# A change to a kernel

A Trainium2 kernel in raw Bass for eight cores. Each change is traced through the code before it is run; then its result is given, and at the end why.

## The inputs

From the reference program:

~~~python
D_MODEL = 4096
BATCH = 2
SEQ = 4096
DEPTH = 1
CHUNK = 64
Q_BLOCK = 128
D_MIX = D_MODEL
D_CONV = D_MIX // 2
CONV_WIDTH = 3
N_HEADS = 16
V_HEAD_DIM = 128
D_ATTN = N_HEADS * V_HEAD_DIM
QK_NOPE_DIM = 128
ROPE_DIM = 64
QK_HEAD_DIM = QK_NOPE_DIM + ROPE_DIM
Q_LORA = 1024
KV_LORA = 512
ROPE_THETA = 10000.0
NORM_EPS = 1e-6
ATTN_SCALE = QK_HEAD_DIM ** -0.5
PROJ_SIZES = (D_CONV, D_CONV, D_CONV, D_CONV, Q_LORA, KV_LORA, ROPE_DIM, D_ATTN)
D_IN_PROJ = sum(PROJ_SIZES)
PROJ_SPLITS = tuple(int(v) for v in np.cumsum(PROJ_SIZES)[:-1])
kernel_name = "hymba_shortconv_mla_hybrid_block"
def setup_inputs(seed: int = 0) -> dict:
    key = jax.random.key(seed)
    ks = jax.random.split(key, 12)
    nrm = jax.random.normal
    return {
        "x": nrm(ks[0], (BATCH, SEQ, D_MODEL), jnp.float32),
        "g_in": 1.0 + 0.02 * nrm(ks[1], (DEPTH, D_MODEL), jnp.float32),
        "w_in": nrm(ks[2], (DEPTH, D_MODEL, D_IN_PROJ), jnp.float32) * D_MODEL ** -0.5,
        "conv_w": nrm(ks[3], (DEPTH, CONV_WIDTH, D_CONV), jnp.float32) * CONV_WIDTH ** -0.5,
        "q_norm_g": 1.0 + 0.02 * nrm(ks[4], (DEPTH, Q_LORA), jnp.float32),
        "w_uq": nrm(ks[5], (DEPTH, Q_LORA, N_HEADS * QK_HEAD_DIM), jnp.float32) * Q_LORA ** -0.5,
        "kv_norm_g": 1.0 + 0.02 * nrm(ks[6], (DEPTH, KV_LORA), jnp.float32),
        "w_ukv": nrm(ks[7], (DEPTH, KV_LORA, N_HEADS * (QK_NOPE_DIM + V_HEAD_DIM)), jnp.float32) * KV_LORA ** -0.5,
        "w_out": nrm(ks[8], (DEPTH, D_MIX, D_MODEL), jnp.float32) * D_MIX ** -0.5,
        "g_final": 1.0 + 0.02 * nrm(ks[9], (D_MODEL,), jnp.float32),
    }
~~~

## The kernel

This version passes the check below. Parts that the changes do not touch are left out, as marked.

~~~python
import contextlib
import numpy as np
import concourse.bass as bass
import concourse.mybir as mybir
from concourse.bass_utils import run_bass_kernel_spmd
F32 = mybir.dt.float32
F32R = mybir.dt.float32r
BF16 = mybir.dt.bfloat16
AF = mybir.ActivationFunctionType
ALU = mybir.AluOpType
AX = mybir.AxisListType
NCORES = 8
D = 4096
S = 4096
EPS = 1e-6
ATTN_SCALE = 192 ** -0.5
KB = 1024
SB0 = 16640
Z_END = 207 * KB + 512
# ... lines 20 to 23 left out
NXB = 3
NWC = 16
NOA = 8
PLAN = (
    (0, 1232, (360, 360, 512)),
    (1232, 1072, (280, 280, 512)),
    (2304, 944, (432, 512)),
    (3248, 848, (464, 384)),
)
NMAX = max(p[1] for p in PLAN)
NAMAX = max(p[1] - p[2][-1] for p in PLAN)
NBMAX = max(p[2][-1] for p in PLAN)
NMIN = min(p[1] for p in PLAN)
XTMAX = max((p[0] + 127) // 128 for p in PLAN)
PASSES = ((0, 4), (4, 8), (8, 16), (16, 24), (24, 32))
NP = len(PASSES)
X_AT = {at: (4 + 2 * i, 6 + 2 * i)
        for i, at in enumerate((5, 8, 14, 16, 18, 20, 28, 30, 32, 34, 40, 42, 44, 46))}
KG_OF_B = (4, 5, 6, 7, 0, 1, 2, 3)
class Count:
    final = False
    def __init__(self, sem, step):
        self.sem = sem
        self.step = step
        self.n = 0
        self.at = {}
    def __call__(self, *names):
        self.n += self.step
        for name in names:
            if name is not None:
                self.at[name if isinstance(name, tuple) else (name,)] = self.n
        return self.sem, self.step
    def of(self, *name):
        return self.sem, self.at[name] if Count.final else self.at.get(name, 0)
# ... lines 58 to 63 left out
    def wait_ge(self, sem, value):
        if value > self.seen.get(id(sem), 0):
            self.seen[id(sem)] = value
            self.e.wait_ge(sem, value)
# ... lines 68 to 74 left out
class Zone:
    def __init__(self, *spans):
        self.spans = [[(a + 63) // 64 * 64, b] for a, b in spans]
    def take(self, n):
        for s in self.spans:
            if s[0] + n <= s[1]:
                at = s[0]
                s[0] = (at + n + 63) // 64 * 64
                return at
        assert False, (n, self.spans)
    def left(self):
        return [tuple(s) for s in self.spans if s[1] - s[0] >= 64]
def carve(spans, taken):
    for x, y in taken:
        out = []
        for a, b in spans:
            if y <= a or x >= b:
                out.append((a, b))
# ... lines 93 to 96 left out
class Shared:
    def __init__(self, nc, stack):
# ... lines 99 to 102 left out
        self.tiles = {}
        self.psum = stack.enter_context(nc.psum_tensor("ps", [128, 8, 512], F32))
# ... lines 105 to 108 left out
class Core:
    def __init__(self, sh, place):
        self.sh, self.place, self.d, self.psum = sh, place, sh.d, sh.psum
        self.nc = sh.nc
        self.tag = "_" + "abcd"[place]
        self.s0, self.n, self.blocks = PLAN[place]
# ... lines 115 to 119 left out
    def shapes(self):
        s0, n, blocks = self.s0, self.n, self.blocks
        self.e0 = s0 + n
        self.eP = (self.e0 + 127) // 128 * 128
        self.eT = self.eP // 128
        self.n2 = n + 32
        self.nB = blocks[-1]
        self.nA = n - self.nB
        self.NG = len(blocks)
        self.GA = self.NG - 1
        self.gA = blocks[0]
        self.TB = self.nB // 128
        starts = [sum(blocks[:i]) for i in range(self.NG)]
        self.GRP = [(a, a + w) for a, w in zip(starts, blocks)]
        self.J = 8 // self.NG
        own0 = (s0 + 127) // 128 * 128
        self.ltiles = [("own", t, min(128, self.e0 - t), 32 + t - s0) for t in range(own0, self.e0, 128)]
        self.nown = len(self.ltiles)
        self.ltiles += [("far", t, 128, None) for t in range(0, own0, 128)]
        self.NT = len(self.ltiles)
        self.NM = 8 - self.NG
    def sb(self, name, off, shape, dt=F32, end=Z_END):
        nb_ = int(np.prod(shape)) * (2 if dt == BF16 else 4)
        assert off % 32 == 0 and off + nb_ <= end, (name, off, nb_, end)
        t = self.nc.alloc_sbuf_tensor_at(name + self.tag, [128] + list(shape), dt, offset=SB0 + off)
        self.at[name] = off
        return t
    def common(self, name, off, shape, dt=F32):
        if name not in self.sh.tiles:
            self.sh.tiles[name] = self.nc.alloc_sbuf_tensor_at(name, [128] + list(shape), dt, offset=SB0 + off)
        self.at[name] = off
        return self.sh.tiles[name]
    def zsb(self, zone, name, shape, dt=F32):
        return self.sb(name, zone.take(int(np.prod(shape)) * (2 if dt == BF16 else 4)), shape, dt)
    def place_tiles(self):
        n, n2, eP, eT, nA, nB = self.n, self.n2, self.eP, self.eT, self.nA, self.nB
        sb, zsb, common = self.sb, self.zsb, self.common
        self.at = {}
        Z_RB = 128 + 64 * n2
        Z_R = Z_RB + 8 * n2
        Z_K = Z_R + 28 * KB
        Z_P = Z_K + 3840
        Z_C = Z_END - 10 * eP
# ... lines 163 to 181 left out
        self.CKVN = sb("CKVN", Z_C, [4, eP], BF16)
        self.K2 = sb("K2", Z_C + 8 * eP, [eP], BF16)
# ... lines 184 to 186 left out
        while 4 * KB * (NU - 6) + 2 * KB * (NU - 6) + 4 * n + 600 > pz.left()[0][1] - pz.left()[0][0]:
# ... lines 188 to 217 left out
        far = self.NT > self.nown
# ... lines 219 to 228 left out
        self.CQG = sb("CQG", Z_P + 32 * n, [8, n], BF16)
# ... lines 230 to 245 left out
        self.WQ = [sb("WQ%d" % i, Z_R + (16 + 8 * i) * KB, [8, 256], BF16) for i in range(2)]
        self.WKV = [sb("WKV%d" % i, Z_R + (20 - 20 * i) * KB, [4, 512], BF16) for i in range(2)]
# ... lines 248 to 256 left out
        if ya < Z_RB:
            rest = [(0, ya), (ya_end, Z_R), (wo_end, Z_END)]
        elif ya < Z_C:
            rest = [(0, Z_R), (wo_end, ya), (ya_end, Z_END)]
        else:
            rest = [(0, Z_R), (wo_end, Z_C), (ya_end, Z_END)]
# ... lines 263 to 291 left out
        def one(name, step=1):
# ... lines 293 to 298 left out
        self.T = one("products_done")
        self.V = one("vector_done")
        self.A = one("scalar_done")
# ... lines 302 to 313 left out
        self.wq_in = ring("wq_in", 2)
        self.wkv_in = ring("wkv_in", 2)
# ... lines 316 to 325 left out
    def cut(self, b_, g):
        return self.psum[:, b_, 0:self.blocks[g]]
# ... lines 328 to 330 left out
    def xk(self, kc, g):
        c0, c1 = self.cols(g)
# ... lines 333 to 341 left out
    def plan_squares(self):
        queue, self.sq_at = [], {}
        def push(c):
            queue.extend([("part", c, 0), ("part", c, 1), None, None, None, None, ("add", c, 0), ("add", c, 1), ("add", c, 2)])
        def ease(at, m):
            got = [queue.pop(0) for _ in range(min(m, len(queue)))]
            self.sq_at[at] = [x for x in got if x]
        for p, (k0, k1) in enumerate(PASSES):
# ... lines 350 to 356 left out
            for j in range(self.J, 2 * NF):
                for g in range(self.NG):
                    ease((p, j, g), 1 if p < NP - 1 else 2)
                if p == NP - 1 and j == 7:
                    ease("rest", 99)
# ... lines 362 to 366 left out
    def xtile(self, T):
        kind, tok, wd, col = self.ltiles[T]
        return self.XG[:, :, col:col + wd] if kind == "own" else self.xb[T % NXB][:, :, :]
    def lat_banks(self, T):
        return T % 4, 6 + T % 2
    def plan_attention(self):
        s0, GRP, blocks = self.s0, self.GRP, self.blocks
        per = []
        for g, (a, b) in enumerate(GRP):
            last_t = (s0 + b + 127) // 128
            for i in range(0, last_t, 2):
                ti = []
                for j in range(i, min(i + 2, last_t)):
                    off = max(0, 128 * j - (s0 + a))
                    m1 = min(max(0, 128 * j + 64 - (s0 + a)), b - a)
                    ti.append((j, off, m1))
                per.append((g, ti, i == 0, i + 2 >= last_t))
        self.per = per
        SP_ = self.SP_ = len(per)
        self.NS = NS = 16 * SP_
# ... lines 387 to 389 left out
        for i, x in enumerate(per):
            nx, pv = per[(i + 1) % SP_], per[i - 1]
            ops = 1 if all(t[1] == 0 for t in x[1]) else 2
            need.append(0.84 * width(x) + 200 * ops + 200 * (ops - 1) - (2 * width(nx) + width(pv)) / 2.4)
        rank = sorted(range(SP_), key=lambda i: -need[i])
        def deal(us):
            at = [0] * SP_
            left = len(us)
            while left:
                for i in rank[:left]:
                    at[i] += 1
                left -= min(left, SP_)
            out, k = [], 0
            for i in range(SP_):
                out.append(us[k:k + at[i]])
                k += at[i]
            return out
        def qk_units(h):
            return [("q", h, g, part) for g in range(self.NG) for part in range(2)] + \
# ... lines 409 to 416 stand in the diff
            c = sum(1 for q in per if q[0] == per[(x + 1) % SP_][0])
            return (0, 1, 2, 3, 4) if c > 4 else (0, 1, 1, 2, 3) if c > 3 else (0, 1, 1, 2, 2)
        self.units_at = [[] for _ in range(NS)]
        self.finish_at = [[] for _ in range(NS)]
        self.gb_of, self.block_end = [], []
        banks, nu = [6, 7], 0
        todo, slow, ended = [], [], None
        for x in range(NS):
            h, i = divmod(x, SP_)
            g, ti, first, last = per[i]
            if i == 0:
                todo = [[] for _ in range(SP_)]
                if h < 15:
                    us = qk_units(h + 1)
                    pr = h // 2 + 1
                    if pr < 8:
                        vu = v_units(pr)
                        half = (len(vu) + 1) // 2
                        us += vu[:half] if h % 2 == 0 else vu[half:]
                    todo = deal(us)
            if first:
                self.block_end.append(None)
            gb = len(self.block_end) - 1
            self.gb_of.append(gb)
            for u in todo[i]:
                self.bank_of[u] = banks[nu % len(banks)]
                nu += 1
                self.units_at[x].append(u)
            if h == 14 and i == SP_ - 1:
                banks = [7]
            if ended is not None:
                slow += [(x + q, ended, piece) for piece, q in enumerate(spread(x - 1))]
                ended = None
            while slow and slow[0][0] <= x:
                at, gb_, piece = slow.pop(0)
                self.finish_at[x].append((gb_, piece))
                if piece == 1:
                    self.bank_of["sum", gb_] = banks[nu % len(banks)]
                    nu += 1
            if last:
# ... lines 457 to 462 stand in the diff
            if piece == 1:
                self.bank_of["sum", gb_] = 4 + self.NGB % 2
        self.tail1, self.tail2 = rest[:3], rest[3:]
        self.EB = [(0, 0)]
        fill = [(kg, dt, g) for kg in range(7) for dt, g in self.EB]
        order = sorted(sorted(range(3, SP_), key=lambda i: -need[i])[:len(fill)])
        self.early_at = {}
        for k_, i in enumerate(order):
            self.early_at.setdefault(i, []).append(fill[k_])
        self.early = {x for xs in self.early_at.values() for x in xs}
        self.WCE = max(1, int(NS * 0.85) // 64)
    def step(self, x):
        h, i = divmod(x, self.SP_)
        return (h, i) + tuple(self.per[i])
    def whole(self, ti):
        return len(ti) == 2 and all(t[1] == 0 for t in ti)
    def masked(self, g, ti):
        at = self.s0 + self.GRP[g][0]
        return [(p_, off, m1) for p_, (j, off, m1) in enumerate(ti) if m1 > off or (m1 > 0 and 128 * j >= at)]
# ... lines 482 to 489 left out
    def take(b, *frees):
        for count, name in held.get(b, ()):
            pe.wait_ge(*count.of(*name))
        held[b] = frees
# ... lines 494 to 500 left out
def pe_mm(pe, o, l, r, start, stop):
    return pe.e.matmul(o, l, r, start=start, stop=stop, skip_group_check=True)
def pe_opening(C, pe, take):
    T, V, A, NG, J = C.T, C.V, C.A, C.NG, C.J
    pe.wait_ge(*V.of("ones"))
    for _ in range(WARM[C.place]):
        pe_mm(pe, C.psum[:, 7, 0:128], C.ones16[:, :], C.ones16[:, :], True, True)
    C.nb = 0
    def product(p, j, g, b_, kc):
# ... lines 510 to 516 left out
        m = pe_mm(pe, C.cut(b_, g), C.uw[u % C.NU][:, kc - k0, :], C.xk(kc, g), kc == k0, kc == k1 - 1)
        if kc == k1 - 1:
            m.then_inc(*T(("o", p, j, g)))
    for p, (k0, k1) in enumerate(PASSES):
        k2 = k1 - (1 if p == 0 else 2)
        for kc in range(k0, k2):
# ... lines 523 to 529 left out
        for j in range(J, 2 * NF):
# ... lines 531 to 535 left out
            if p == NP - 1 and j == 8:
                hi, lo = C.sq0[0][:, 0, :], C.sq0[0][:, 1, :]
                pe.wait_ge(*V.of("lo"))
                for g in range(NG):
# ... lines 540 to 544 left out
                    pe_mm(pe, C.cut(b_, g), C.ones16[:, :], lo[:, a:b], False, True).then_inc(*T(("nrm", g)))
# ... lines 546 to 551 left out
def pe_project(C, pe, take, i, halo):
    T, V, NG = C.T, C.V, C.NG
    w = C.WS[i % 2]
    for g in range(NG):
# ... lines 556 to 558 left out
        c0, c1 = C.cols(g, halo)
        for kc in range(32):
# ... lines 561 to 577 left out
    T, V = C.T, C.V
# ... lines 579 to 591 left out
        for kc in range(32):
# ... lines 593 to 611 left out
def pe_trans(C, pe, take, t, b_):
    T, V = C.T, C.V
    kind, tok, wd, col = C.ltiles[t]
    pt = C.psum[:, b_, :].bitcast(BF16)
# ... lines 616 to 620 left out
    pe.e.transpose(pt[:, 512:512 + wd], C.kr[t % 2][0:wd, :, :].rearrange("p a b -> p (a b)"), ident).then_inc(*T(("tr", t)))
def pe_queries(C, pe, take):
    T, V, A, NG, NM = C.T, C.V, C.A, C.NG, C.NM
    pend = []
    C.nb = 0
    def sums(m, g, s):
# ... lines 627 to 629 left out
        pe_mm(pe, C.cut(NM + g, g), C.ones16[:, :], s, m == 0, m == 7).then_inc(*T(("ss", m, g)))
    for i in range(24):
        m = i if i < 8 else i - 8
        w = C.WS[(64 + i) % 2]
        for g in range(NG):
            b_ = C.nb % NM
            C.nb += 1
            a, b = C.GRP[g]
# ... lines 638 to 641 left out
            for kc in range(32):
                if kc % 8 == 0:
                    pe.wait_ge(*V.of("ws", 4 * (64 + i) + kc // 8))
                mm_ = pe_mm(pe, C.cut(b_, g), w[:, kc, :], C.xk(kc, g), kc == 0, kc == 31)
                if g == NG - 1 and kc % 8 == 7:
                    mm_.then_inc(*T(("pw", 64 + i, kc // 8), ("pj", 64 + i, g) if kc == 31 else None))
                elif kc == 31:
                    mm_.then_inc(*T(("pj", 64 + i, g)))
                if kc == 15 and len(pend) > (1 if i < 8 else 0):
                    sums(*pend.pop(0))
# ... lines 652 to 654 left out
            if i < 8:
                pend.append((m, g, C.sq2[(m * NG + g) % 3][:, 0:b - a]))
            if i == 9 and g == 0:
                while pend:
                    sums(*pend.pop(0))
def pe_unit(C, pe, take, u):
    T, V, A = C.T, C.V, C.A
    b_ = C.bank_of[u]
    if u[0] == "q":
        _, h, g, part = u
        a, b = C.GRP[g]
        take(b_, (V, u))
        pe.wait_ge(*C.wq_in[h % 2].of(h))
        for kc in range(8):
            m = pe_mm(pe, C.cut(b_, g), C.WQ[h % 2][:, kc, part * 128:(part + 1) * 128], C.CQG[:, kc, a:b], kc == 0, kc == 7)
    elif u[0] == "k":
        _, h, c0 = u
        c1 = min(c0 + 512, C.eP)
        w = C.WKV[(h // 2) % 2]
        take(b_, (A, u))
        pe.wait_ge(*C.wkv_in[(h // 2) % 2].of(h // 2))
        for kc in range(4):
            m = pe_mm(pe, C.psum[:, b_, 0:c1 - c0], w[:, kc, (h % 2) * 128:(h % 2) * 128 + 128], C.CKVN[:, kc, c0:c1], kc == 0, kc == 3)
    else:
        _, p, t0 = u
        w = C.WKV[p % 2]
        take(b_, (A, u))
        pe.wait_ge(*C.wkv_in[p % 2].of(p))
        for t_ in range(min(2, C.eT - t0)):
            for kc in range(4):
# ... lines 685 to 690 stand in the diff
    a, b = C.GRP[g]
# ... lines 692 to 702 stand in the diff
    w = C.blocks[gb % C.NG]
    take(b_, (C.A, ("inv", gb)))
    pe.wait_ge(*C.V.of("ls", gb))
# ... lines 706 to 722 stand in the diff
        for gb_, piece in C.finish_at[x]:
            if piece == 1:
# ... lines 725 to 734 stand in the diff
        m.then_inc(*T(("pv", x)))
    for gb_, piece in C.tail1:
        if piece == 1:
            pe_sums(C, pe, take, gb_)
def pe_a(C, pe, take, r, kg, d, g):
    T, V = C.T, C.V
    a, b = C.GRP[g]
    i = 4 * r + kg // 2
    bk = C.abank(r, d, g)
# ... lines 744 to 746 left out
    for kcc in range(4):
        kc = 4 * kg + kcc
# ... lines 749 to 754 left out
        m = pe_mm(pe, C.psum[:, bk, 0:b - a], C.WO[i % C.NW][:, c:c + 128], src, kc == 0, kc == 31)
    if g == C.GA - 1 and (kg == 7 or (d == 1 and kg % 2)):
        m.then_inc(*T(("oa", 2 * r + d) if kg == 7 else None, ("wo", i) if d == 1 else None))
def pe_out_a(C, pe, take):
    tail = list(C.tail2)
    for r in range(16):
        for kg in range(8):
            for d in range(2):
# ... lines 763 to 765 left out
                if tail and kg > 0:
                    gb_, piece = tail.pop(0)
                    if piece == 1:
                        pe_sums(C, pe, take, gb_)
def pe_out_b(C, pe, take):
    T, V, A, TB, NW = C.T, C.V, C.A, C.TB, C.NW
    def product(ct, kg, t_):
# ... lines 773 to 778 left out
        t0, t1 = t_ * 128, (t_ + 1) * 128
        for kcc in range(4):
# ... lines 781 to 785 left out
            src = C.YB[:, kc, t0:t1] if kc < 16 else C.G[:, kc - 16, C.nA + t0:C.nA + t1]
            m = pe_mm(pe, C.psum[:, C.bbank(ct, t_), :], src, w[:, kcc], kc == 16, kc == 15)
# ... lines 788 to 790 left out
    for ct in range(8):
# ... lines 792 to 796 left out
        for kg in range(8):
            for t_ in range(TB):
                product(ct, kg, t_)
            if ct == 0 and kg == 1:
                pe.wait_ge(*V.of("lo_a"))
                for g in range(C.GA):
# ... lines 803 to 805 left out
                    pe_mm(pe, C.psum[:, 2 + g, 0:b - a], C.ones16[:, :], C.loA[:, a:b], False, True).then_inc(*T(("nrm_a", g)))
def act_early(C, act):
    act.wait_ge(*C.V.of("tbl"))
    act.e.activation(out=C.tbl[:, 1:2], in_=C.tbl[:, 0:1], func=AF.Copy, scale=1.0).then_inc(*C.A("tbl"))
# ... lines 810 to 816 left out
def act_opening(C, act):
    T, V, A = C.T, C.V, C.A
    made = 0
    def make(upto):
        nonlocal made
        while made <= min(upto, len(C.units) - 1):
# ... lines 823 to 829 left out
            for k in range(k1 - k0):
                act.e.activation(out=C.uw[u % C.NU][:, k, :], in_=C.ust[u % C.NU][:, k, :], func=AF.Copy,
                                 scale=C.g_in[:, k0 + k:k0 + k + 1]).then_inc(*A(("uw", u, k), ("cast", u) if k == k1 - k0 - 1 else None))
            made += 1
    def squares(at):
        for what, c, i in C.sq_at[at]:
# ... lines 836 to 842 left out
            act.e.activation(out=C.sq0[i][:, :, :], in_=C.XG[:, 4 * c + 2 * i:4 * c + 2 * i + 2, 32:C.n2],
                             func=AF.Square, scale=1.0).then_inc(*A(("sq", c, i)))
    for p in range(NP):
        u = 2 * NF * p
        make(u + C.NU - 1)
        for j in range(2 * NF):
# ... lines 849 to 852 left out
            if p == NP - 1 and j == 7:
                squares("rest")
                act.wait_ge(*C.hraw_in.of("all"))
                act.e.activation(out=C.hsq[:, :], in_=C.hraw[:, :, :].rearrange("p k t -> p (k t)"),
                                 func=AF.Square, scale=1.0).then_inc(*A("hsq"))
            if p == NP - 1 and j == 8:
                act.wait_ge(*T.of("nrm", C.NG - 1))
                for g in range(C.NG):
                    c0, c1 = C.cols(g)
                    act.e.activation(out=C.RB[:, c0:c1], in_=C.cut(C.nrm_bank + g & 7, g), func=AF.Sqrt,
                                     scale=1.0 / D, bias=C.EPSA).then_inc(*A(("rb", g)))
                act.wait_ge(*T.of("nrm", C.NG))
                act.e.activation(out=C.RB[:, 30:32], in_=C.psum[:, C.nrm_bank + C.NG & 7, 0:2], func=AF.Sqrt,
                                 scale=1.0 / D, bias=C.EPSA).then_inc(*A(("rb", C.NG)))
def act_conv(C, act):
    T, V, A = C.T, C.V, C.A
    for f in range(16):
        iB, iz, iC, ih = C.conv_tiles(f)
        if f < NF:
            zt = C.PBZ[f][1]
            act.wait_ge(*V.of("zr", f))
            act.e.activation(out=zt[:, :], in_=zt[:, :], func=AF.Silu, scale=1.0).then_inc(*A(("silu", f)))
        else:
            zt = C.ZT[f % 2]
            for g in range(C.NG):
                a, b = C.GRP[g]
                act.wait_ge(*V.of("ev", iz, g))
                act.e.activation(out=zt[:, a:b], in_=zt[:, a:b], func=AF.Silu, scale=1.0).then_inc(
                    *A(("silu", f) if g == C.NG - 1 else None))
            if f == 15:
                act.e.activation(out=C.stat[0][:, 7:8], in_=C.EPSA, func=AF.Sqrt, scale=1.0).then_inc(*A())
# ... lines 884 to 887 left out
        act.e.activation(out=C.CC[:, :], in_=C.UU[:, 30:30 + C.n], func=AF.Copy, scale=C.convw[:, 3 * f:3 * f + 1]).then_inc(*A(("cc", f)))
def act_latents(C, act):
    T, V, A = C.T, C.V, C.A
    act.wait_ge(*V.of("yc", 15))
    for t in range(C.NT):
        kind, tok, wd, col = C.ltiles[t]
        if C.nown <= t + 1 < C.NT:
            for c in range(4):
# ... lines 896 to 899 left out
                act.e.activation(out=C.sq[n % 2][:, :].rearrange("p (k t) -> p k t", k=8), in_=C.xtile(t + 1)[:, 8 * c:8 * c + 8, :],
                                 func=AF.Square, scale=1.0).then_inc(*A(("lsq", t + 1, c)))
# ... lines 902 to 907 left out
        if kind == "far":
            act.e.activation(out=st[0:wd, 2:3], in_=sx, func=AF.Sqrt, scale=1.0 / D, bias=C.EPSA).then_inc(*A(("sx", t)))
        if t > 0:
            act.wait_ge(*A.of("l2", t - 1))
        act.e.activation(out=C.junk[0:wd, :], in_=lat, func=AF.Square, scale=1.0, accum_out=st[0:wd, 0:1]).then_inc(*A(("l2", t)))
        act.wait_ge(*V.of("s1", t))
        act.wait_ge(*A.of("l2", t))
        act.e.activation(out=st[0:wd, 3:4], in_=st[0:wd, 0:1], func=AF.Sqrt, scale=1.0 / 512, bias=st[0:wd, 1:2]).then_inc(*A(("s3", t)))
def act_queries(C, act):
    T, V, A, NG = C.T, C.V, C.A, C.NG
    act.wait_ge(*T.of("tr", C.NT - 1))
    for m in range(8):
        for g in range(NG):
            a, b = C.GRP[g]
# ... lines 922 to 925 left out
            act.e.activation(out=C.sq2[n % 3][:, 0:b - a], in_=C.cut(n % C.NM, g), func=AF.Square, scale=1.0).then_inc(*A(("sq2", m, g)))
    for m in range(16):
        for g in range(NG):
            a, b = C.GRP[g]
            if m == 1 and g == 0:
                act.wait_ge(*V.of("rq"))
                act.e.activation(out=C.RQB[:, :], in_=C.RQB[:, :], func=AF.Sqrt, scale=1.0 / 1024, bias=C.EPSA).then_inc(*A("rqs"))
            act.wait_ge(*V.of("qe", 8 + m, g))
            act.e.activation(out=C.G[:, m, a:b], in_=C.zt[(8 * NG + m * NG + g) % 2][:, 0:b - a], func=AF.Silu, scale=1.0).then_inc(*A(("gate", m, g)))
def act_evict(C, act, u):
    if u is None or u[0] == "q":
        return
    T, A = C.T, C.A
    b_ = C.bank_of[u]
    act.wait_ge(*T.of(*u))
    if u[0] == "k":
        _, h, c0 = u
        c1 = min(c0 + 512, C.eP)
        if h >= 2:
            act.wait_ge(*T.of("qk", (h - 1) * C.SP_ - 1))
        act.e.activation(out=C.KH[h % 2][:, c0:c1], in_=C.psum[:, b_, 0:c1 - c0], func=AF.Copy, scale=1.0).then_inc(*A(u))
    else:
        _, p, t0 = u
        m = min(2, C.eT - t0)
        if p >= 2:
            act.wait_ge(*T.of("pv", (2 * p - 2) * C.SP_ - 1))
        act.e.activation(out=C.VH[p % 2][:, t0:t0 + m, :], in_=C.psum[:, b_, 0:256 * m].rearrange("p (t d) -> p t d", t=m),
                         func=AF.Copy, scale=1.0).then_inc(*A(u))
def act_inverse(C, act, gb):
# ... lines 955 to 958 left out
    act.e.activation(out=C.rl[:, 0:w], in_=C.psum[:, C.bank_of["sum", gb], 0:w], func=AF.Ln, scale=1.0).then_inc(*C.A(("ln", gb)))
    act.wait_ge(*C.A.of("ln", gb))
    act.e.activation(out=C.rl[:, 0:w], in_=C.rl[:, 0:w], func=AF.Exp, scale=-1.0).then_inc(*C.A(("inv", gb)))
def act_attention(C, act):
    T, V, A = C.T, C.V, C.A
    for u in C.first_units:
        act_evict(C, act, u)
    act.wait_ge(*A.of("gate", 15, C.NG - 1))
    left = None
    for x in range(C.NS):
        h, i, g, ti, first, last = C.step(x)
# ... lines 970 to 980 stand in the diff
                act.e.activation(out=pt[:, p_, off:w], in_=C.psum[:, sp + p_, off:w], func=AF.Exp, scale=ATTN_SCALE).then_inc(
                    *A(("exp", x) if p_ == len(ti) - 1 else None))
        for u in C.units_at[x]:
            act_evict(C, act, left)
            left = u
        if not C.units_at[x]:
            act_evict(C, act, left)
            left = None
        for gb, piece in C.finish_at[x]:
            if piece == 2:
                act_inverse(C, act, gb)
        if i == C.SP_ - 1:
# ... lines 993 to 997 left out
def act_out(C, act):
    T, V, A, TB = C.T, C.V, C.A, C.TB
    for dt in range(32):
# ... lines 1001 to 1003 left out
        act.e.activation(out=(C.sqA if dt else C.acA)[:, :], in_=C.HA[dt][:, :], func=AF.Square, scale=1.0).then_inc(*A(("sqa", dt)))
    act.wait_ge(*T.of("nrm_a", C.GA - 1))
    for g in range(C.GA):
        a, b = C.GRP[g]
        act.e.activation(out=C.acA[:, a:b], in_=C.psum[:, 2 + g, 0:b - a], func=AF.Sqrt, scale=1.0 / D, bias=C.EPSA).then_inc(*A(("ra", g)))
    for ct in range(8):
        for t_ in range(TB):
# ... lines 1011 to 1014 left out
            act.e.activation(out=C.jk[:, :], in_=h_, func=AF.Square, scale=1.0, accum_out=f_[:, ct:ct + 1]).then_inc(*A(("b2", ct, t_)))
# ... lines 1016 to 1019 left out
            act.e.activation(out=f_[:, 9:10], in_=f_[:, 7:8], func=AF.Sqrt, scale=1.0 / D, bias=f_[:, 8:9]).then_inc(*A(("f9", t_)))
            act.wait_ge(*V.of("f10", t_))
            for c in range(1, 8, 2):
                h_ = C.HB[c][:, t_, :]
                act.wait_ge(*V.of("gf", c, t_))
                act.e.activation(out=h_, in_=h_, func=AF.Copy, scale=f_[:, 10:11]).then_inc(*A(("fin_b", t_, c)))
# ... lines 1026 to 1037 left out
def dve_weights(C, dve, q):
# ... lines 1039 to 1042 left out
    elif i > 13:
# ... lines 1044 to 1051 left out
def dve_opening(C, dve):
    T, V, A, NG = C.T, C.V, C.A, C.NG
# ... lines 1054 to 1073 left out
    def invert(c0, c1):
        dve.e.reciprocal(out=C.RB[:, c0:c1], in_=C.RB[:, c0:c1]).then_inc(*V(("inv", c0)))
        dve.wait_ge(*V.of("inv", c0))
        dve_tt(dve, C.RB2[:, c0:c1], C.RB[:, c0:c1], C.RB[:, c0:c1], ALU.mult).then_inc(*V("inv2"))
# ... lines 1078 to 1127 left out
def dve_conv(C, dve):
    T, V, A, NG, n2 = C.T, C.V, C.A, C.NG, C.n2
    nb = C.conv_bank
    def products(i, halo=False):
        nonlocal nb
        for g in range(NG):
            c0, c1 = C.cols(g, halo)
            dve.wait_ge(*T.of("pj", i, g))
            yield g, C.psum[:, nb % 8, 0:c1 - c0], c0, c1
            nb += 1
    dve.wait_ge(*V.of("inv2"))
    for f in range(16):
# ... lines 1140 to 1142 left out
        if f >= NF:
            if f == NF or f == NF + 1:
                dve.wait_ge(*V.now())
            for g, o, c0, c1 in products(iB):
                dve_tt(dve, gg[:, c0 - 32:c1 - 32], o, C.RB[:, c0:c1], ALU.mult).then_inc(*V(("ev", iB, g)))
            dve_tile(C, dve, iB + 2)
            for g, o, c0, c1 in products(iz):
                dve_tt(dve, zt[:, c0 - 32:c1 - 32], o, C.RB[:, c0:c1], ALU.mult).then_inc(*V(("ev", iz, g)))
# ... lines 1151 to 1153 left out
        for g, o, c0, c1 in products(iC, True):
            dve_tt(dve, C.T1[:, c0:c1], o, C.RB2[:, c0:c1], ALU.mult).then_inc(*V(("ev", iC, g)))
# ... lines 1156 to 1163 left out
        elif f < NF + 8:
# ... lines 1165 to 1171 left out
        for g, o, c0, c1 in products(ih, True):
            dve.wait_ge(*V.of("ev", iC, g))
            dve_tt(dve, C.UU[:, c0:c1], o, C.T1[:, c0:c1], ALU.mult).then_inc(*V(("ev", ih, g)))
        dve_tile(C, dve, ih + 2)
        for j in (1, 2):
            dve.wait_ge(*(A.of("cc", f) if j == 1 else V.now()))
            dve.e.scalar_tensor_tensor(out=C.CC[:, :], in0=C.UU[:, 30 + j:30 + j + C.n], scalar=C.convw[:, 3 * f + j:3 * f + j + 1],
                                       in1=C.CC[:, :], op0=ALU.mult, op1=ALU.add).then_inc(*V(("cj", f, j)))
        dve.wait_ge(*V.now())
        if f >= 2:
            dve.wait_ge(*C.ysp_out[f % 2].of(f - 2))
        dve_tt(dve, yc[:, :], gg[:, :], C.CC[:, :], ALU.mult).then_inc(*V(("yc", f)))
def dve_latents(C, dve):
    T, V, A = C.T, C.V, C.A
    for f in (14, 15):
        dve.wait_ge(*C.ysp_out[f % 2].of(f))
    dve.wait_ge(*V.of("yc", 15))
    if C.eP > C.e0:
        dve.e.memset(C.CKVN[:, :, C.e0:C.eP], 0.0).then_inc(*V())
        dve.e.memset(C.K2[:, C.e0:C.eP], 0.0).then_inc(*V())
    for t in range(C.NT):
        kind, tok, wd, col = C.ltiles[t]
        if C.nown <= t + 1 < C.NT:
            for c in range(4):
                n = 4 * (t + 1 - C.nown) + c
                q, o = C.sq[n % 2], C.sa2[n % 6]
                dve.wait_ge(*A.of("lsq", t + 1, c))
                dve_tt(dve, q[:, 0:512], q[:, 0:512], q[:, 512:1024], ALU.add).then_inc(*V(("sh", t + 1, c)))
                dve.wait_ge(*V.of("sh", t + 1, c))
                if n >= 6:
# ... lines 1202 to 1206 left out
        lat, rope, sx = C.psum[0:wd, bA, :], C.psum[0:wd, bB, 0:64], C.psum[0:wd, bB, 64:65]
# ... lines 1208 to 1211 left out
        if kind == "own":
# ... lines 1213 to 1240 left out
def dve_keys(C, dve, t, b_):
    kind, tok, wd, col = C.ltiles[t]
    pt = C.psum[:, b_, :].bitcast(BF16)
    dve.wait_ge(*C.T.of("tr", t))
    dve.e.tensor_copy(out=C.CKVN[:, :, tok:tok + wd], in_=pt[:, 0:512].rearrange("p (k t) -> p k t", k=4)[:, :, 0:wd]).then_inc(*C.V())
    dve.e.tensor_copy(out=C.K2[:, tok:tok + wd], in_=pt[:, 512:512 + wd]).then_inc(*C.V(("k2", t)))
def dve_queries(C, dve):
    T, V, A, NG, NM = C.T, C.V, C.A, C.NG, C.NM
    nb = 0
    for m in range(8):
        for g in range(NG):
            a, b = C.GRP[g]
# ... lines 1253 to 1258 left out
            dve.e.tensor_scalar(out=C.CQG[:, m, a:b], in0=C.cut(nb % NM, g), scalar1=C.g_q[:, m:m + 1], scalar2=None, op0=ALU.mult).then_inc(*V(("qe", m, g)))
# ... lines 1260 to 1262 left out
    for m in range(16):
        for g in range(NG):
            a, b = C.GRP[g]
            if m == 1 and g == 0:
                dve.wait_ge(*T.of("ss", 7, NG - 1))
                for h2 in range(NG):
                    a2, b2 = C.GRP[h2]
                    dve_tt(dve, C.RQB[:, a2:b2], C.cut(NM + h2, h2), C.RB[:, 32 + a2:32 + b2], ALU.mult).then_inc(*V(("rq", h2)))
# ... lines 1271 to 1285 left out
            dve_tt(dve, C.zt[(8 * NG + k) % 2][:, 0:b - a], C.cut(nb % NM, g), C.RB[:, 32 + a:32 + b], ALU.mult).then_inc(*V(("qe", 8 + m, g)))
            nb += 1
        dve_tile(C, dve, 72 + m + 2)
def dve_evict(C, dve, u):
    if u is None or u[0] != "q":
        return
    _, h, g, part = u
# ... lines 1293 to 1295 left out
    if h >= 2:
        dve.wait_ge(*C.T.of("qk", C.last_x(h - 2, g)))
    dve_tt(dve, dst[h % 2][:, a:b], C.cut(C.bank_of[u], g), sc[:, a:b], ALU.mult).then_inc(*C.V(u))
def dve_finish(C, dve, gb, piece):
    T, V, A = C.T, C.V, C.A
# ... lines 1301 to 1312 left out
    elif piece == 4:
        dve.wait_ge(*V.of("rg", gb))
        dve.wait_ge(*T.of("pv", C.block_end[gb]))
        dve_tt(dve, gate, C.psum[:, 4 + gb % 2, 0:w], C.rl[:, 0:w], ALU.mult).then_inc(*V(("fin", gb)))
def dve_sum(C, dve, x):
    T, V, A = C.T, C.V, C.A
    h, i, g, ti, first, last = C.step(x)
    w = C.blocks[g]
    gb = C.gb_of[x]
    acc, pt = C.ACC[gb % 2], C.PT[x % 4]
    dve.wait_ge(*A.of("exp", x))
# ... lines 1324 to 1330 left out
    if C.whole(ti):
        if first:
            dve.e.tensor_copy(out=acc[:, :, 0:w], in_=pt[:, :, 0:w]).then_inc(*V(("sum", x)))
        else:
            dve_tt(dve, acc[:, :, 0:w], acc[:, :, 0:w], pt[:, :, 0:w], ALU.add).then_inc(*V(("sum", x)))
        return
    for p_ in range(2 if first else len(ti)):
        if p_ >= len(ti):
            dve.e.memset(acc[:, p_, 0:w], 0.0).then_inc(*V(("sum", x)))
            continue
        off = ti[p_][1]
        if not first:
            dve_tt(dve, acc[:, p_, off:w], acc[:, p_, off:w], pt[:, p_, off:w], ALU.add).then_inc(*V(("sum", x)))
            continue
        if off:
            dve.e.memset(acc[:, p_, 0:off], 0.0).then_inc(*V(("sum", x)))
        dve.e.tensor_copy(out=acc[:, p_, off:w], in_=pt[:, p_, off:w]).then_inc(*V(("sum", x)))
def dve_attention(C, dve):
    T, V, A = C.T, C.V, C.A
# ... lines 1350 to 1354 left out
    for x in range(C.NS):
        h, i, g, ti, first, last = C.step(x)
# ... lines 1357 to 1362 left out
        for p_, off, m1 in C.masked(g, ti):
            dve.wait_ge(*A.of("exp", x))
            dve.e.memset(C.PT[x % 4][64:128, p_, off:m1], 0.0).then_inc(*V(("ms", x)))
# ... lines 1366 to 1375 left out
def dve_out_a(C, dve):
    T, V, A, GA, nA = C.T, C.V, C.A, C.GA, C.nA
    dve.wait_ge(*V.now())
    for dt in range(32):
# ... lines 1380 to 1387 left out
        else:
            dve_tt(dve, h_[:, :], C.psum[:, b0, 0:C.gA], xa[:, :], ALU.add).then_inc(*V(("ha", dt), ("aca", dt)))
# ... lines 1390 to 1397 left out
def dve_out_b(C, dve):
    T, V, A, TB, nA = C.T, C.V, C.A, C.TB, C.nA
# ... lines 1400 to 1411 left out
    def evict(ct, t_):
# ... lines 1413 to 1419 left out
        dve_tt(dve, C.HB[ct][:, t_, :], C.psum[:, C.bbank(ct, t_), :], C.XR[j % C.NXR][:, :], ALU.add).then_inc(*V(("hb", ct, t_)))
# ... lines 1421 to 1457 left out
def pool_program(C, pool):
    T, V, A = C.T, C.V, C.A
# ... lines 1460 to 1476 left out
    def load_other(t):
        if C.nown <= t < C.NT:
            for c in range(2):
                i = 2 * (t % NXB) + c
                load(C.xb[t % NXB][:, c * 16:(c + 1) * 16, :],
                     C.d["x_tile"][C.ltiles[t][1] // 128, :, c * 2048:(c + 1) * 2048].rearrange("p (k t) -> p k t", k=16)).then_inc(*C.xb_in[i](t))
# ... lines 1483 to 1491 left out
    def load_wq(h):
        if h < 16:
            load(C.WQ[h % 2][:, :, :], C.d["w_uq_t"][h].rearrange("p (k c) -> p k c", k=8)).then_inc(*C.wq_in[h % 2](h))
    def load_wkv(p):
        if p < 8:
            load(C.WKV[p % 2][:, :, :], C.d["w_ukv_t"][p].rearrange("p (k c) -> p k c", k=4)).then_inc(*C.wkv_in[p % 2](p))
# ... lines 1498 to 1511 left out
    for x in range(C.NS):
# ... lines 1513 to 1516 left out
        if i == C.SP_ - 1:
# ... lines 1518 to 1520 left out
            if h % 2 == 0 and h // 2 + 2 < 8:
                pool.wait_ge(*T.of("k", h + 1, (C.eP - 1) // 512 * 512))
# ... lines 1523 to 1527 left out
    sp.e.dma_start(out=C.g_in[:, :], in_=C.d["g_in_t"]).then_inc(*C.g_in_in("all"))
# ... lines 1529 to 1532 left out
    sp.e.dma_start(out=C.ust[u % C.NU][:, 0:k1 - k0, :],
                   in_=C.d["w_in_t"][j, :, k0 * 128:k1 * 128].rearrange("p (k t) -> p k t", k=k1 - k0)).then_inc(*C.ust_in[u % C.NU](u))
# ... lines 1535 to 1545 left out
    sp.e.dma_start(out=C.stg[q % 3][:, :, :], in_=C.d["w_in_t"][i, :, c * 1024:(c + 1) * 1024].rearrange("p (k t) -> p k t", k=8)).then_inc(*C.stg_in[q % 3](q))
# ... lines 1547 to 1550 left out
def sp_program(C, sp):
    T, V, A, TB, NW, nA, n = C.T, C.V, C.A, C.TB, C.NW, C.nA, C.n
# ... lines 1553 to 1574 left out
    def load_cs(t):
        if t < C.NT:
            if t >= 3:
                sp.wait_ge(*V.of("t2", t - 3))
            sp.e.dma_start(out=C.cst[t % 3][:, :], in_=d["cs_key"][C.ltiles[t][1] // 128]).then_inc(*C.cst_in[t % 3](t))
# ... lines 1580 to 1597 left out
        sp.e.dma_start(out=d["ysp"][f, :, 0:n], in_=C.YC[f % 2][:, :]).then_inc(*C.ysp_out[f % 2](f))
# ... lines 1599 to 1642 left out
        sp.e.dma_start(out=C.YA[:, f, :], in_=d["ysp"][f, :, 0:nA]).then_inc(*C.ya_in("all"))
# ... lines 1644 to 1646 left out
    sp.wait_ge(*T.of("pv", C.NS - 1))
    sp.e.dma_start(out=C.gfin[:, :], in_=d["gfin_t"]).then_inc(*C.gfin_in("all"))
# ... lines 1649 to 1657 left out
        sp.e.dma_start(out=C.YB[:, f, :], in_=d["ysp"][f, :, nA:n]).then_inc(*C.yb_in("all"))
# ... lines 1659 to 1703 left out
def emit(sh, cores, place_d, block):
# ... lines 1705 to 1711 left out
        only = [eng.engine]
# ... lines 1713 to 1726 left out
    def _(e):
        run_all("pe", pe_program, e)
    @block.scalar
    def _(e):
        run_all("act", act_program, e)
    @block.vector
    def _(e):
        run_all("dve", dve_program, e)
    @block.gpsimd
    def _(e):
        run_all("pool", pool_program, e)
    @block.sync
    def _(e):
# ... lines 1740 to 1772 left out
        for C in cores:
# ... lines 1774 to 1784 left out
    tiles = []
# ... lines 1786 to 1823 left out
def kernel(x, g_in, w_in, conv_w, q_norm_g, w_uq, kv_norm_g, w_ukv, w_out, g_final):
# ... lines 1825 to 1831 left out
    for c in range(8):
        b, k = divmod(c, 4)
        s0, n, blocks = PLAN[k]
# ... lines 1835 to 1837 left out
        own = xb[s0:s0 + n]
# ... lines 1839 to 1861 left out
    for c in range(8):
        b, k = divmod(c, 4)
        s0, n, blocks = PLAN[k]
# ... lines 1865 to 1870 left out
~~~

## The check

Each version is built for the chip and then run in the instruction-level simulator with its race detector on. The run must end, and the outputs must be finite and agree with the reference within bounds. A version can fail by a data race, a semaphore race, a deadlock, NaN or inf, wrong values, a read of memory that it has not written, or a refusal by the build. The simulator fills memory that was never written with NaN and refuses most reads of bytes that still belong to an earlier tile. The race detector takes semaphore waits and drains, with what follows from them, as order. Queue order serves between TensorE's matmuls and transposes, except in the row-tile case below; on another engine it does not order a compute instruction's write after an earlier compute instruction's read, whatever the distance. It also counts as data races, when nothing orders them, two engines on one PSUM bank and 32-partition quadrant, reads included; two matmuls from different row tiles of one tiling mode into one bank and quadrant; and two Pool instructions in which different Q7 cores both read or both write the same 16 partitions, the cores being counted from each operand's start partition. A wait on an engine's compute instruction covers its earlier compute instructions. Most reads of SBUF or PSUM bytes last written under another tensor's name are refused, padding included.

## Change 1, to the kernel above

~~~diff
--- before.py
+++ after.py
@@ -409,8 +409,18 @@
                 [("k", h, c0) for c0 in range(0, self.eP, 512)]
         def v_units(p):
             return [("v", p, t0) for t0 in range(0, self.eT, 2)]
+        def same_size(u, v):
+            if u[0] != v[0] or (u[0] == "q" and u[2] != v[2]):
+                return False
+            if u[0] == "k":
+                return min(u[2] + 512, self.eP) - u[2] == min(v[2] + 512, self.eP) - v[2]
+            return u[0] == "q" or min(u[2] + 2, self.eT) - u[2] == min(v[2] + 2, self.eT) - v[2]
         self.bank_of = {}
         self.first_units = qk_units(0) + v_units(0)
+        self.first_pairs, rest = [], list(self.first_units)
+        while rest:
+            u = rest.pop(0)
+            self.first_pairs.append((u, rest.pop(0) if rest and same_size(u, rest[0]) else None))
         for i, u in enumerate(self.first_units):
             self.bank_of[u] = i % 8
         def spread(x):
@@ -457,6 +467,7 @@
                 self.block_end[gb] = x
                 ended = gb
         self.NGB = len(self.block_end)
+        self.halved = {x for x in range(NS) if not self.units_at[x] and self.whole(per[x % SP_][1])}
         self.last_made = [u for us in self.units_at for u in us][-1]
         rest = [(gb_, piece) for _, gb_, piece in slow] + [(ended, piece) for piece in range(5)]
         for gb_, piece in rest:
@@ -685,6 +696,38 @@
                 c0 = (t0 + t_) * 128
                 m = pe_mm(pe, C.psum[:, b_, t_ * 256:(t_ + 1) * 256], C.CKVN[:, kc, c0:c0 + 128], w[:, kc, 256:512], kc == 0, kc == 3)
     m.then_inc(*T(u))
+def pe_operands(C, pe, u):
+    if u[0] == "q":
+        _, h, g, part = u
+        a, b = C.GRP[g]
+        pe.wait_ge(*C.wq_in[h % 2].of(h))
+        return [(C.WQ[h % 2][:, kc, part * 128:(part + 1) * 128], C.CQG[:, kc, a:b], C.cut(C.bank_of[u], g), kc == 0, kc == 7)
+                for kc in range(8)]
+    if u[0] == "k":
+        _, h, c0 = u
+        c1 = min(c0 + 512, C.eP)
+        w = C.WKV[(h // 2) % 2]
+        pe.wait_ge(*C.wkv_in[(h // 2) % 2].of(h // 2))
+        return [(w[:, kc, (h % 2) * 128:(h % 2) * 128 + 128], C.CKVN[:, kc, c0:c1], C.psum[:, C.bank_of[u], 0:c1 - c0], kc == 0, kc == 3)
+                for kc in range(4)]
+    _, p, t0 = u
+    w = C.WKV[p % 2]
+    pe.wait_ge(*C.wkv_in[p % 2].of(p))
+    return [(C.CKVN[:, kc, t * 128:t * 128 + 128], w[:, kc, 256:512], C.psum[:, C.bank_of[u], (t - t0) * 256:(t - t0) * 256 + 256], kc == 0, kc == 3)
+            for t in range(t0, min(t0 + 2, C.eT)) for kc in range(4)]
+def pe_unit_pair(C, pe, take, u, v):
+    T, V, A = C.T, C.V, C.A
+    take(C.bank_of[u], (V if u[0] == "q" else A, u))
+    take(C.bank_of[v], (V if v[0] == "q" else A, v))
+    def half(o, l, r, at, start, stop):
+        return pe.e.matmul(o, l[at:at + 64], r[at:at + 64], start=start, stop=stop, skip_group_check=True, tile_position=(at, 0))
+    for (l0, r0, o0, first, last), (l1, r1, o1, _, _) in zip(pe_operands(C, pe, u), pe_operands(C, pe, v)):
+        half(o0, l0, r0, 0, first, False)
+        half(o1, l1, r1, 64, first, False)
+        m0 = half(o0, l0, r0, 64, False, last)
+        m1 = half(o1, l1, r1, 0, False, last)
+    m0.then_inc(*T(u))
+    m1.then_inc(*T(v))
 def pe_qk(C, pe, take, x):
     T, V, A = C.T, C.V, C.A
     h, i, g, ti, first, last = C.step(x)
@@ -692,11 +735,13 @@
     for part in range(2):
         pe.wait_ge(*V.of("q", h, g, part))
     for p_, (j, off, m1) in enumerate(ti):
-        take(2 * (x % 2) + p_, (A, ("exp", x)))
+        take(2 * (x % 2) + p_, (A, ("exp0" if x in C.halved and p_ == 0 else "exp", x)))
         pe.wait_ge(*A.of("k", h, 512 * (j // 4)))
         o = C.psum[:, 2 * (x % 2) + p_, off:b - a]
         pe_mm(pe, o, C.KH[h % 2][:, j * 128:j * 128 + 128], C.QN[h % 2][:, a + off:b], True, False)
         m = pe_mm(pe, o, C.K2[:, j * 128:j * 128 + 128], C.TQ[h % 2][:, a + off:b], False, True)
+        if p_ == 0 and x in C.halved:
+            m.then_inc(*T(("qk0", x)))
     m.then_inc(*T(("qk", x)))
 def pe_sums(C, pe, take, gb):
     b_ = C.bank_of["sum", gb]
@@ -706,17 +751,20 @@
     pe_mm(pe, C.psum[:, b_, 0:w], C.onesr[:, :], C.ls[:, 0:w], True, True).then_inc(*C.T(("sum", gb)))
 def pe_attention(C, pe, take):
     T, V, A = C.T, C.V, C.A
-    for u in C.first_units:
-        pe_unit(C, pe, take, u)
+    for u, v in C.first_pairs:
+        if v is None:
+            pe_unit(C, pe, take, u)
+        else:
+            pe_unit_pair(C, pe, take, u, v)
     pe_qk(C, pe, take, 0)
     for x in range(C.NS):
         h, i, g, ti, first, last = C.step(x)
         w = C.blocks[g]
         gb = C.gb_of[x]
+        if x + 1 < C.NS:
+            pe_qk(C, pe, take, x + 1)
         for u in C.units_at[x]:
             pe_unit(C, pe, take, u)
-        if x + 1 < C.NS:
-            pe_qk(C, pe, take, x + 1)
         if h == 15:
             for kg, dt, eg in C.early_at.get(i, ()):
                 pe_a(C, pe, take, 0, kg, dt, eg)
@@ -725,10 +773,13 @@
                 pe_sums(C, pe, take, gb_)
         if first:
             take(4 + gb % 2, (V, ("fin", gb)))
-        pe.wait_ge(*A.of("exp", x))
+        if x not in C.halved:
+            pe.wait_ge(*A.of("exp", x))
         if C.masked(g, ti):
             pe.wait_ge(*V.of("ms", x))
         for p_, (j, off, m1) in enumerate(ti):
+            if x in C.halved:
+                pe.wait_ge(*A.of("exp" if p_ else "exp0", x))
             pe.wait_ge(*A.of("v", h // 2, j // 2 * 2))
             m = pe_mm(pe, C.psum[:, 4 + gb % 2, off:w], C.VH[(h // 2) % 2][:, j, (h % 2) * 128:(h % 2) * 128 + 128],
                       C.PT[x % 4][:, p_, off:w], first and p_ == 0, last and p_ == len(ti) - 1)
@@ -970,11 +1021,15 @@
         w = C.blocks[g]
         sp = 2 * (x % 2)
         pt = C.PT[x % 4]
-        act.wait_ge(*T.of("qk", x))
+        act.wait_ge(*T.of("qk0" if x in C.halved else "qk", x))
         if x >= 4:
             act.wait_ge(*T.of("pv", x - 4))
             act.wait_ge(*V.of("sum", x - 4))
-        if C.whole(ti):
+        if x in C.halved:
+            act.e.activation(out=pt[:, 0, 0:w], in_=C.psum[:, sp, 0:w], func=AF.Exp, scale=ATTN_SCALE).then_inc(*A(("exp0", x)))
+            act.wait_ge(*T.of("qk", x))
+            act.e.activation(out=pt[:, 1, 0:w], in_=C.psum[:, sp + 1, 0:w], func=AF.Exp, scale=ATTN_SCALE).then_inc(*A(("exp", x)))
+        elif C.whole(ti):
             act.e.activation(out=pt[:, :, 0:w], in_=C.psum[:, sp:sp + 2, 0:w], func=AF.Exp, scale=ATTN_SCALE).then_inc(*A(("exp", x)))
         else:
             for p_, (j, off, m1) in enumerate(ti):
~~~

### Trace

1. Hunks in order.
 - `same_size` and `first_pairs`: group consecutive `first_units` of equal shape; banks stay `i % 8`.
 - `halved`: steps without units whose two key tiles are both whole.
 - `pe_operands`, `pe_unit_pair`: new. Each 128-row product becomes two 64-row matmuls with `tile_position=(at, 0)`; they read WQ/WKV/CQG/CKVN, write the two units' banks, and increment T once per unit.
 - `pe_qk`: frees its first bank on `exp0` in halved steps and adds T `qk0`.
 - `pe_attention`: walks the pairs, moves `pe_qk(x + 1)` before the units of x, and splits the `exp` wait.
 - `act_attention`: splits the exponential in two for halved steps, with A names `exp0` and `exp`.

2. Pairing, on place 0 (blocks 360, 360, 512; eP = 1280; eT = 10). `qk_units(0)` gives q(0,g0,0), q(0,g0,1), then g1, g2, then k at 0, 512, 1024; `v_units(0)` gives t0 = 0, 2, 4, 6, 8. Pairs: the three q pairs; k0 with k512 (both 512 wide); k1024 (256 wide) against v0 differs in kind, so k1024 is alone; then v0 with v2, v4 with v6, and v8 alone. Within a pair the lists have equal length (8, 4 or 8), so `zip` loses nothing. The local `rest` is assigned afresh later. This closes.

3. Banks and waits of the pairs. The first pair uses banks 0 and 1. The ninth unit, k1024 (index 8), reuses bank 0, and its `take` waits for V of q(0,g0,0). v0 is index 9, bank 1, and v2 is bank 2, each waiting on V of an older q. DVE evicts q units and ACT evicts k and v units; `act_evict` waits on T of the unit, which is already incremented. No wait points forward to a unit not yet issued, and the two banks of a pair are distinct. Closed for deadlock.

4. Operands. `l[at:at+64]` and `r[at:at+64]` slice partitions 0-63 or 64-127 of both operands. The Trainium skill's matmul page says the tile row must match where the operands start in SBUF, at 0/32/64/96; 0 and 64 match. The output starts at partition 0, matching column 0. The output has 128 partitions, so the tile is 64 rows by 128 columns. The printed code gives no reason for a refusal here.

5. Accumulation in the pair. Per kc the order is: o0 from row tile 0 (start on kc 0), o1 from row tile 64 (start on kc 0), o0 from row tile 64, o1 from row tile 0. Each output gets one start, first in its list, and the sum over the two halves is the full K = 128 product. For v units, the second t starts at column 256 of the same bank and clears only bits; the first t has finished its group in program order. If every write lands in order, the values are right.

6. Are the writes ordered? For u = q(0,g0,0), kc = 0: `half(o0, l0, r0, 0, first, False)` writes bank 0, columns 0-359, all four quadrants, from row tile 0. Then `m0 = half(o0, l0, r0, 64, False, last)` writes the same bank, columns and quadrants from row tile 64. Between them stands only `half(o1, l1, r1, 64, first, False)`, which writes bank 1 and has neither an increment nor a wait. The only increments are `m0.then_inc(*T(u))` and `m1.then_inc(*T(v))` after the whole loop, and the `pe.wait_ge` calls in `pe_operands` all run before the first matmul. So nothing orders the two writes except the TensorE queue.

7. Does queue order suffice? The check grants it between TensorE instructions except across row tiles, and lists two matmuls from different row tiles of one tiling mode into one bank and quadrant as a race. The Trainium skill's PSUM page says that different row tiles cannot access the same bank at the same time, that software must ensure the synchronization, and that such a pair raised the collision error or silently gave wrong sums. The matmul page says matmuls start and complete in program order, but concurrent row tiles start about 4 ns apart while each streams 360 columns, so queue order alone does not keep two row tiles' writes to one bank apart. Interleaving o1 does not help: it puts o0's next write behind o1 in row tile 64, not behind o0 in row tile 0. The same occurs for o1 (64, then 0), and again at each kc boundary: o0 from 64, then o0 from 0. This is a race in the first pair on every core.

8. The move of `pe_qk(x + 1)`. Could the last step of a head wait on a unit that PE has not issued? Step (h+1, 0) needs q of group 0 and k at c0 = 0. `deal` hands units out in list order, q first, then k, then v. On place 0 with h = 14, 9 units go to 10 steps, so the last step holds at most k at 1024; in earlier heads (11 or 12 units) it holds at most v units. On place 3, 12 units go to 31 steps, so at most k at 3584 is last. Neither is needed by step 0. No cycle. `load_wq` waits are partly left out, so whether a Pool wait uses `qk` as a proxy for the units cannot be settled.

9. The halved steps. `whole` means two key tiles, so `m` at p_ = 0 increments `qk0` and the last one `qk`. ACT waits `qk0`, reads bank sp, then waits `qk` and reads bank sp + 1, while PE may write only sp + 1: different banks. Step x + 2 takes the first bank after `exp0` of x and the second after `exp`. PV waits `exp0` for tile 0 and `exp` for tile 1; where the step is masked it waits `ms` first, and that memset follows `exp`. `dve_sum` waits `exp`, which covers `exp0` as the earlier ACT instruction. PT reuse keeps its `pv` and `sum` waits of x - 4. This closes.

10. Ranking. The certain fault is the unsynchronized pair of row tiles into one bank in `pe_unit_pair`, met at the first attention units, before any halved step or reordered `pe_qk` runs. The unseen Pool waits are only a possibility and come later. The forecast is a data race reported on PSUM between matmuls of row tiles 0 and 64.

Verdict before the run: it fails with a data race (chance of passing: 4 in 100).

### Result

The version failed with a data race.

~~~text
PsumBankConflict: PSUM bank conflict (core 0): PE WRITE(ps) and the earlier PE WRITE(ps) both use PSUM bank 0, partitions 0-31, and nothing orders them: the earlier instruction is PE instruction #9187 and engine PE is only synchronized with PE instructions through #9186. PSUM collision: two Tensor Engine matmuls from different row tiles (stationary operands at SBUF partitions 0 and 64, tiling mode 64x128) write the same PSUM bank quadrant (partitions 0-127 and 0-127) without ordering. The PE array runs different row tiles of one tiling mode concurrently; on trn2 this is NRT error 1004 (PSUM_COLLISION) at 4 or more fp32 columns per matmul and silently wrong sums at 1-2 columns.
Prior Instruction I-28237 :  PE Matmult out=[dt.float32@ps_set:[[4096, 128], [1, 360]]] in=[dt.bfloat16@CQG_a_126_set:[[9856, 64], [1, 360]], dt.bfloat16@WQ0_a_151_set:[[2048, 64], [1, 128]]] start_tensor_calc=True stop_tensor_calc=False tile_size=(64, 128) tile_position=(0, 0) 
Current Instruction I-28239 :  PE Matmult out=[dt.float32@ps_set:[[4096, 128], [1, 360]]] in=[dt.bfloat16@CQG_a_126_set+630784:[[9856, 64], [1, 360]], dt.bfloat16@WQ0_a_151_set+131072:[[2048, 64], [1, 128]]] start_tensor_calc=False stop_tensor_calc=False tile_size=(64, 128) tile_position=(64, 0) 
~~~

## Trying a fix

Steps 6 and 7 found it: PE #9187 (I-28237) is o0 from row tile 0 and I-28239 is o0 from row tile 64, both on bank 0 and not ordered. A repair that keeps both row tiles on one bank needs a completed wait or an explicit drain at each tile switch within that bank. Splitting the loop into two passes needs one per pair, provided v units start once per bank.

~~~diff
--- before.py
+++ after.py
@@ -714,5 +714,5 @@
     w = C.WKV[p % 2]
     pe.wait_ge(*C.wkv_in[p % 2].of(p))
-    return [(C.CKVN[:, kc, t * 128:t * 128 + 128], w[:, kc, 256:512], C.psum[:, C.bank_of[u], (t - t0) * 256:(t - t0) * 256 + 256], kc == 0, kc == 3)
+    return [(C.CKVN[:, kc, t * 128:t * 128 + 128], w[:, kc, 256:512], C.psum[:, C.bank_of[u], (t - t0) * 256:(t - t0) * 256 + 256], kc == 0 and t == t0, kc == 3)
             for t in range(t0, min(t0 + 2, C.eT)) for kc in range(4)]
 def pe_unit_pair(C, pe, take, u, v):
@@ -722,7 +722,12 @@
     def half(o, l, r, at, start, stop):
         return pe.e.matmul(o, l[at:at + 64], r[at:at + 64], start=start, stop=stop, skip_group_check=True, tile_position=(at, 0))
-    for (l0, r0, o0, first, last), (l1, r1, o1, _, _) in zip(pe_operands(C, pe, u), pe_operands(C, pe, v)):
-        half(o0, l0, r0, 0, first, False)
-        half(o1, l1, r1, 64, first, False)
+    pairs = list(zip(pe_operands(C, pe, u), pe_operands(C, pe, v)))
+    for (l0, r0, o0, first, _), (l1, r1, o1, _, _) in pairs:
+        m0 = half(o0, l0, r0, 0, first, False)
+        m1 = half(o1, l1, r1, 64, first, False)
+    m0.then_inc(*T())
+    m1.then_inc(*T(("half", u)))
+    pe.wait_ge(*T.of("half", u))
+    for (l0, r0, o0, _, last), (l1, r1, o1, _, _) in pairs:
         m0 = half(o0, l0, r0, 64, False, last)
         m1 = half(o1, l1, r1, 0, False, last)
~~~

Each bank sees one row tile before the wait and the other after it, and both final first-pass matmuls are counted. The second v column group now relies on the bits that the first start cleared, so the second pass adds to both groups. T gains two counts per pair, through names. Left to chance are the Pool waits that are not printed, beside the moved pe_qk, and the halved steps. Chance of passing: 77 in 100.

The patched version passed the check.

The pass confirms the row-tile order and, in one run together, the moved `pe_qk` and the halved steps; it was not run on a chip. It tests neither the wait nor `kc == 0 and t == t0` alone. The patch cures the fault and keeps the whole change, but gives up overlap between a pair's two passes. T does gain two counts per pair, but not both through names: `T()` carries no name, only `T(("half", u))` does.

## Why change 1 failed

The rule that decides the case stands in the check and on the Trainium skill's PSUM page: different row tiles of one tiling mode may not write one bank and quadrant without ordering. In-order matmul completion does not lift it, because the streams of different row tiles can overlap. Before the change, `pe_unit` gave each product all 128 rows in one matmul, so there were no row tiles and queue order served.

A chip may be harmed: at 4 or more fp32 columns the PSUM page measured error 1004, and here there are 360; whether the writes overlap with o1's matmul between them was not run on a chip.

The trace in hindsight. The forecast was right. Step 7 decided it, on the writes that step 6 had laid out. Step 9's "PE may write only sp + 1" is false. After `qk0`, PE can go on to the units of the step before in banks 6 and 7 and to PV in `4 + gb % 2`; these are other banks, so its close stands. Step 5's account of the v units holds for the changed order only: with the halves in two passes, a second start in the first pass would clear the first column group's bits before its second half is added. Step 8's "12 units go to 31 steps" on place 3 is true of h = 14 only: in earlier heads 8 v units join them, which makes 20, and the last step holds at most v units, so its close stands. Step 8 left the Pool waits open because lines are left out. The patched version keeps the moved `pe_qk` and the halved steps whole, and its pass shows that the check finds no fault in them.

To carry over. When a full-height matmul is split into row tiles that accumulate into one PSUM bank, check that something other than the TensorE queue orders each tile's write after the other's; interleaving a second unit's matmul does not.
